# A change to a kernel

A Trainium2 kernel in raw Bass. Each change is traced through the code before it is run; then its result is given, and at the end why.

## The inputs

From the reference program:

~~~python
D_MODEL = 1024
BATCH = 1
SEQ = 256
DEPTH = 1
GRID_W = 64
CTX_LEN = 256
HEAD_DIM = 64
N_Q_HEADS = 8
N_KV_HEADS = 2
Q_GROUP = N_Q_HEADS // N_KV_HEADS
ATT_Q_W = N_Q_HEADS * HEAD_DIM
ATT_KV_W = N_KV_HEADS * HEAD_DIM
Q_BLOCK = 128
ROPE_THETA = 10000.0
ROPE_AXIS_DIM = HEAD_DIM // 2
HY_W = D_MODEL // 4
HY_ORDER = 2
HY_SHORT = 3
HY_BANDS = 16
HY_EMB = 2 * HY_BANDS + 1
HY_FFN = 64
HY_DECAY_TARGET = 1e-2
HY_DECAY_SHORT_PCT = 0.3
HY_DECAY_LONG_PCT = 1.5
FN_GROUPS = 4
FN_GROUP_W = D_MODEL // 16
FN_W = FN_GROUPS * FN_GROUP_W
MIX_W = ATT_Q_W + HY_W + FN_W
N_BRANCH = 3
OFF_Q = 0
OFF_K = OFF_Q + ATT_Q_W
OFF_V = OFF_K + ATT_KV_W
OFF_HY = OFF_V + ATT_KV_W
OFF_FN = OFF_HY + (HY_ORDER + 1) * HY_W
OFF_GATE = OFF_FN + FN_W
IN_W = OFF_GATE + N_BRANCH * D_MODEL
N_EXPERTS = 16
EXPERT_FF = 2 * D_MODEL
CAPACITY_FACTOR = 2
EPS = 1e-6
DEPTH_2 = 2
RWKV_WIDTH = D_MODEL // 4
RWKV_HEADS = RWKV_WIDTH // HEAD_DIM
RWKV_DECAY_LORA = 64
RWKV_ICLR_LORA = 64
MLA_V = 64
def setup_inputs(seed=0):
    out = dict(first_inputs(seed))
    for name, value in second_inputs(seed + 1).items():
        if name != "x":
            out[name + "_2"] = value
    return out
def setup_inputs(seed=0):
    import zlib
    import numpy as np
    out = dict(_drawn_inputs(seed))
    spreads = {}
    factors = {'ctx': 3.986,
     'norm1_g': 5.975,
     'norm2_g': 6.934,
     'q_gain': 8.0,
     'k_gain': 8.0,
     'hy_short_b': 7.852,
     'hy_f_b1': 6.227,
     'hy_f_b2': 5.088,
     'hy_f_freq': 8.0,
     'rwkv_w_up_2': 8.0,
     'rwkv_a_up_2': 3.103,
     'rwkv_k_k_2': 5.522,
     'rwkv_k_a_2': 5.595,
     'rwkv_ln_g_2': 8.0,
     'rwkv_ln_b_2': 8.0,
     'mla_q_norm_g_2': 8.0,
     'mla_kv_norm_g_2': 8.0,
     'ret_gn_g_2': 7.663}
    for name, (base, spread) in spreads.items():
        noise = np.random.default_rng([zlib.crc32(name.encode()), seed]).standard_normal(out[name].shape)
        drawn = base * np.exp(spread * noise) if base else spread * noise
        out[name] = jnp.asarray(drawn.astype(out[name].dtype))
    for name, factor in factors.items():
        out[name] = (out[name] * factor).astype(out[name].dtype)
    return out
~~~

## The kernel

This version passes the check below. Parts that the changes do not touch are left out, as marked.

~~~python
from contextlib import ExitStack
import numpy as np
import concourse.bass as bass
from concourse import mybir
P = 128
D = 1024
KD = D // P
T = 256
NT = T // P
HEAD = 64
E = 16
CAP = 2 * T // E
# ... lines 13 to 27 left out
MUL, ADD, SUB, MAX = ALU.mult, ALU.add, ALU.subtract, ALU.max
def shape_tables():
# ... lines 30 to 39 left out
    swap_mla = np.zeros((P, P))
# ... lines 41 to 114 left out
PACKS = dict(
    mixer_consts=dict(tri=(4, P), level_fwd=(8, P), level_bwd=(8, P), ahead=(NT, T), behind=(NT, T),
                      swap_half=(P,), swap_mla=(P,), swap_kpe=(P,)),
# ... lines 118 to 166 left out
def host_layout(i):
# ... lines 168 to 189 left out
    o["positions"] = np.broadcast_to(i["positions_2"].reshape(1, T), (P, T))
    o["w_ada"] = wide_tiles(i["w_ada_2"], 1024)
    for n in "12":
        wi = i[f"w_ff{n}_in_2"]
        o[f"w_ff{n}"] = np.concatenate([panels(interleave(wi[..., :D_FF], wi[..., D_FF:]), 16),
                                        panels(i[f"w_ff{n}_out_2"], 16)], 1)
# ... lines 196 to 201 left out
    o["vec2"] = np.stack([np.concatenate([
# ... lines 203 to 206 left out
        np.broadcast_to(i["ret_log_rate_2"][l].reshape(1, 8), (P, 8))], 1) for l in range(2)])
# ... lines 208 to 236 left out
        self.ring, self.at, self.cols = ring, 0, cols
# ... lines 238 to 257 left out
def stream(nc, st, ring, src, turns, slots, blk, mm, act=None, dve=None, act_wait=()):
    loaded = [st.sem(f"loaded{u}") for u in range(slots)]
    panel_done = st.sem("panel_done")
# ... lines 261 to 264 left out
    with st.block() as block:
        @block.sync
        def _(sp):
            for u in range(slots):
                sp.dma_start(slot[u], src[u]).then_inc(loaded[u], 16)
            if turns > 1:
                with sp.Fori(1, turns) as i:
                    for u in range(slots):
                        sp.wait_ge(panel_done, i * slots + (u + 1 - slots))
                        sp.dma_start(slot[u], src[i * slots + u]).then_inc(loaded[u], 16)
        @block.tensor
        def _(pe):
            with over(pe, turns) as i:
                i = i if turns > 1 else 0
                for u in range(slots):
# ... lines 280 to 283 left out
                    mm(pe, q, u, slot[u].rearrange("p (b n) -> p b n", n=P)).then_inc(panel_done, 1)
        if act:
            @block.scalar
            def _(sc):
                if not dve:
                    sc.sem_inc(bank_free, 2)
                with over(sc, turns) as i:
                    i = i if turns > 1 else 0
                    for u in range(slots):
                        q = i * slots + u
                        sc.wait_ge(panel_done, q + 1)
                        act(sc, q, u).then_inc(act_done if dve else bank_free, 1)
        if dve:
            @block.vector
            def _(ve):
                ve.sem_inc(bank_free, 2)
                with over(ve, turns) as i:
                    i = i if turns > 1 else 0
                    for u in range(slots):
                        q = i * slots + u
                        ve.wait_ge(act_done if act else panel_done, q + 1)
# ... lines 305 to 342 left out
def load_all(nc, pairs):
    with Stage(nc, "load") as st:
        landed = st.sem("landed")
        with st.block() as block:
            @block.sync
            def _(sp):
                for dst, src in pairs:
                    sp.dma_start(dst, src).then_inc(landed, 16)
                sp.wait_ge(landed, 16 * len(pairs))
# ... lines 352 to 355 left out
        landed, turned, copied = st.sem("landed"), st.sem("turned"), st.sem("copied")
# ... lines 357 to 376 left out
def modulation(nc, st, c, ring, ps, src, n_tiles, cond, which, mod, bias):
    slots, per_tile, width = 8, KD // 2, 3 * P
    rows = st.sb("rows", [P, 2, width])
    loaded = [st.sem(f"loaded{u}") for u in range(slots)]
    panel_done, rows_out, turned, added = (st.sem(k) for k in ("panel_done", "rows_out", "turned", "added"))
# ... lines 382 to 385 left out
    with st.block() as block:
        @block.sync
        def _(sp):
            for u in range(slots):
                sp.dma_start(slot[u], src[u]).then_inc(loaded[u], 16)
            with sp.Fori(1, turns) as i:
                for u in range(slots):
                    sp.wait_ge(panel_done, i * slots + (u + 1 - slots))
                    sp.dma_start(slot[u], src[i * slots + u]).then_inc(loaded[u], 16)
        @block.tensor
        def _(pe):
            with pe.Fori(0, turns) as i:
                for t in range(2):
                    pe.wait_ge(rows_out, i * 2 + (t + 1))
                    for j in range(per_tile):
# ... lines 401 to 407 left out
                        mm.then_inc(panel_done, 1)
# ... lines 409 to 414 left out
        def _(sc):
            sc.sem_inc(rows_out, 2)
            with sc.Fori(0, turns) as i:
                for t in range(2):
                    sc.wait_ge(panel_done, i * slots + (t + 1) * per_tile)
# ... lines 420 to 432 left out
def attention(nc, c, ps, ar, q_of, k_of, v_of, out_of, n_heads, n_keys):
    kt = n_keys // P
    with Stage(nc, "attention") as st:
# ... lines 436 to 440 left out
        scored, lowest, exped, inverted, scaled, turned, copied, mixed, stored = (st.sem(n) for n in (
            "scored", "lowest", "exped", "inverted", "scaled", "turned", "copied", "mixed", "stored"))
        units = [(h, t) for h in range(n_heads) for t in range(NT)]
        with st.block() as block:
# ... lines 445 to 476 left out
            def _(ve):
                def head(u):
# ... lines 479 to 489 left out
                for u in range(len(units) + 1):
                    if u < len(units):
                        head(u)
# ... lines 493 to 519 left out
def rotate(nc, c, ps, x, n, rows, swap, cos, sin):
    with Stage(nc, "rotate") as st:
        turned = st.sb("turned", [rows, n, T])
        swapped, by_sin, by_cos = st.sem("swapped"), st.sem("by_sin"), st.sem("by_cos")
        pairs = (n + 1) // 2
        with st.block() as block:
            @block.tensor
            def _(pe):
                for j in range(pairs):
# ... lines 529 to 532 left out
            def _(ve):
                for j in range(pairs):
                    k = min(2, n - 2 * j)
                    tiles = slice(2 * j, 2 * j + k)
                    ve.wait_ge(swapped, j + 1)
                    ve.tensor_tensor(turned[:, tiles], ps[j][0:rows, 0:k * T].rearrange("p (a b) -> p a b", b=T),
                                     sin.unsqueeze(1).broadcast_to([rows, k, T]), MUL).then_inc(by_sin, 1)
                    ve.tensor_tensor(x[:, tiles], x[:, tiles], cos.unsqueeze(1).broadcast_to([rows, k, T]),
                                     MUL).then_inc(by_cos, 1)
                    ve.wait_ge(by_sin, j + 1)
                    ve.wait_ge(by_cos, j + 1)
                    ve.tensor_tensor(x[:, tiles], x[:, tiles], turned[:, tiles], ADD)
def turn_tokens(nc, c, ps, x_of, n, out_of):
    with Stage(nc, "turn_tiles") as st:
        turned, copied = st.sem("turned"), st.sem("copied")
# ... lines 548 to 575 left out
class LongConv:
    def __init__(self, sems, c, ps, bufs, cst, spec, n, z, bias, gate, out):
        self.c, self.ps, self.cst, self.n, self.z, self.bias, self.gate, self.out = c, ps, cst, n, z, bias, gate, out
        self.turned, self.copied, self.transformed, self.products, self.mixed, self.inverse, self.gated = sems
# ... lines 580 to 605 left out
    def dve_mix(self, ve):
        f1, f2, s, bank = self.f1, self.f2, self.spec, lambda f: self.ps[1 + f][:, 0:T]
        for f in range(2):
            ve.wait_ge(self.transformed, 2 * self.n + f + 1)
            ve.tensor_tensor(f1[:, f], bank(f), s(f), MUL)
            ve.tensor_tensor(f2[:, f], bank(2 + f), s(2 + f), MUL)
            ve.tensor_tensor(f1[:, 2 + f], bank(2 + f), s(4 if f == 0 else 1), MUL)
            ve.tensor_tensor(f2[:, 2 + f], bank(f), s(2 + f), MUL).then_inc(self.products, 1)
# ... lines 614 to 624 left out
def project_in(nc, c, ps, ring, I, xT, ctxT, hT, mod, gain, proj, kv, consts, consts_src):
    with Stage(nc, "project_in") as st:
# ... lines 627 to 630 left out
        slots, turns = 6, 3
        none = [0] * SLOTS
        pairs = proj.rearrange("p (q a) t -> p q (a t)", a=2)
        with st.block() as block:
            @block.sync
            def _(sp):
# ... lines 637 to 641 left out
                with sp.Fori(1, turns) as i:
                    for u in range(slots):
                        sp.wait_ge(d.panel_done, i * slots + (u + 1 - slots))
# ... lines 645 to 661 left out
            def _(sc):
# ... lines 663 to 665 left out
                def take(q, u, func):
                    sc.wait_ge(d.panel_done, q + u + 1)
                    sc.activation(pairs[:, q + u], ps[u % 3], func).then_inc(d.bank_free, 1)
# ... lines 669 to 683 left out
def project_out(nc, c, ps, I, ring, early, late, xT, h, mod, gain, proj, mix, router):
    with Stage(nc, "project_out") as st:
# ... lines 686 to 691 left out
        with st.block() as block:
# ... lines 693 to 699 left out
            def _(pe):
                for q in range(panels):
# ... lines 702 to 710 left out
                    mm.then_inc(d.panel_done, 1)
# ... lines 712 to 717 left out
            def _(ve):
                ve.sem_inc(d.bank_free, 2)
                for q in range(panels):
                    ve.wait_ge(d.panel_done, q + 1)
# ... lines 722 to 734 left out
def prepare_heads(nc, c, ps, ar, cst, vec, q, kv, k_other, v_tok):
# ... lines 736 to 739 left out
    sq, root, turned = ar.take(3, 2 * T), ar.take(3, 2 * T), ar.take(3, 2 * T)
    with Stage(nc, "heads") as st:
        squared, summed, rooted, inverted, scaled, swapped, by_sin, by_cos, rotated, v_turned, other = (
            st.sem(n) for n in ("squared", "summed", "rooted", "inverted", "scaled", "swapped", "by_sin", "by_cos",
                                "rotated", "v_turned", "other"))
        with st.block() as block:
# ... lines 746 to 773 left out
            def _(ve):
# ... lines 775 to 780 left out
                for g, w in enumerate((1, 2, 2)):
                    tiles = lambda a: a[:, 0:w * T].rearrange("p (a b) -> p a b", b=T)
                    wide = lambda a: a.unsqueeze(1).broadcast_to([P, w, T])
                    ve.wait_ge(swapped, g + 1)
                    ve.tensor_tensor(tiles(turned[:, g]), tiles(ps[3 + g]), wide(cst["axial_sin"]), MUL)\
                        .then_inc(by_sin, 1)
                    ve.tensor_tensor(tiles(xs[g]), tiles(xs[g]), wide(cst["axial_cos"]), MUL).then_inc(by_cos, 1)
                    ve.wait_ge(by_sin, g + 1)
                    ve.wait_ge(by_cos, g + 1)
                    ve.tensor_tensor(tiles(xs[g]), tiles(xs[g]), tiles(turned[:, g]), ADD).then_inc(rotated, 1)
# ... lines 791 to 796 left out
        sems = [st.sem(n) for n in ("turned", "copied", "transformed", "products", "mixed", "inverse", "gated")]
# ... lines 798 to 879 left out
def route(nc, c, ps, cst, router, hT, place_of, x_sel, slot, slot_loaded, src):
    with Stage(nc, "route") as st:
# ... lines 882 to 892 left out
        slots = st.sb("slots", [P, CAP])
# ... lines 894 to 896 left out
        logits, highest, exped, shared, turned, chain, placed, placed_t, loaded = (
            st.sem(n) for n in ("logits", "highest", "exped", "shared", "turned", "chain", "placed", "placed_t",
                                "loaded"))
# ... lines 900 to 904 left out
        quads = lambda bank: bank.rearrange("p (k n) -> p k n", n=P)
        with st.block() as block:
# ... lines 907 to 950 left out
            def _(sc):
# ... lines 952 to 959 left out
                for t in range(NT):
                    sc.wait_ge(weighted, t + 1)
                    sc.activation(w_tok[:, t, :, 1:4], w_tok[:, t, :, 0:1].broadcast_to([P, E, 3, CAP]), ACT.Copy)\
# ... lines 963 to 971 left out
            def _(ve):
# ... lines 973 to 996 left out
                for t in range(NT):
                    at = placeT[:, t].unsqueeze(2).broadcast_to([P, E, CAP])
                    ve.tensor_tensor(sel[:, t], at, slots.unsqueeze(1).broadcast_to([P, E, CAP]), ALU.is_equal)\
                        .then_inc(chosen, 1)
                for t in range(NT):
                    ve.wait_ge(chosen, t + 1)
                    ve.tensor_tensor(w_tok[:, t, :, 0], sel[:, t], aff[:, t].unsqueeze(2).broadcast_to([P, E, CAP]),
# ... lines 1004 to 1011 left out
class Rotary:
    def __init__(self, st, cst, positions, tables):
        self.cst, self.positions, self.tables = cst, positions, tables
# ... lines 1015 to 1024 left out
    def vector(self, ve):
# ... lines 1026 to 1028 left out
        for j in range(3):
            link(ve.tensor_scalar(self.ang[:, j, 0], self.pos, self.freq[:, 2 * j:2 * j + 1], None, MUL))
            sine(ve, link, self.ang[:, j, 1], self.ang[:, j, 0], self.tmp, False)
            sine(ve, link, self.tables[:, j, 0], self.ang[:, j, 0], self.tmp, True)
        ve.sem_inc(self.angles, 1)
        ve.wait_ge(self.sines, 1)
        for j in range(3):
            ve.tensor_scalar(self.tables[:, j, 1], self.ang[:, j, 0], self.freq[:, 2 * j + 1:2 * j + 2], None, MUL)
    def scalar(self, sc):
        sc.wait_ge(self.angles, 1)
        for j in range(3):
            sc.activation(self.ang[:, j, 0], self.ang[:, j, 1], ACT.Sin)
            m = sc.activation(self.tables[:, j, 0], self.tables[:, j, 0], ACT.Sin)
        m.then_inc(self.sines, 1)
def experts(nc, c, ps, slot, loaded, src, x_sel, place, xT, gate, cst, positions, tables):
    up_panels, down_panels = KD, 4
    slots, n = len(slot), KD + 4
    with Stage(nc, "experts") as st:
# ... lines 1047 to 1051 left out
        rotary = Rotary(st, cst, positions, tables)
        x_ready, panel_done, silu_done, hid_done, turned, turned_out, y_low, y_high, placed, added = (
            st.sem(k) for k in ("x_ready", "panel_done", "silu_done", "hid_done", "turned", "turned_out", "y_low",
                                "y_high", "placed", "added"))
        xs = x_sel.rearrange("p k (e s) -> p k e s", s=CAP)
        quarter = [slice(g * CAP, (g + 1) * CAP) for g in range(4)]
        with st.block() as block:
            @block.sync
            def _(sp):
                rotary.sync(sp)
                for u in range(slots, n):
                    sp.wait_ge(panel_done, u + 1 - slots)
                    sp.dma_start(slot[u % slots], src[0, u]).then_inc(loaded[u % slots], 16)
                with sp.Fori(1, E) as e:
                    for u in range(n):
                        sp.wait_ge(panel_done, e * n + (u + 1 - slots))
                        sp.dma_start(slot[u % slots], src[e, u]).then_inc(loaded[u % slots], 16)
            @block.tensor
            def _(pe):
                with pe.Fori(0, E) as e:
                    pe.wait_ge(x_ready, e + 1)
                    for u in range(up_panels):
# ... lines 1074 to 1079 left out
                        mm.then_inc(panel_done, 1)
# ... lines 1081 to 1085 left out
                    for s in range(down_panels):
# ... lines 1087 to 1093 left out
                        mm.then_inc(panel_done, 1)
# ... lines 1095 to 1104 left out
            def _(sc):
                def tokens(e):
                    sc.activation(x_cur, xs[:, :, e], ACT.Copy).then_inc(x_ready, 1)
                def middle(e, more):
                    sc.wait_ge(panel_done, e * n + up_panels)
# ... lines 1110 to 1114 left out
                    sc.wait_ge(panel_done, e * n + n)
# ... lines 1116 to 1122 left out
            def _(ve):
                ve.sem_inc(added, 1)
                rotary.vector(ve)
                with ve.Fori(0, E) as e:
                    ve.wait_ge(silu_done, e + 1)
                    ve.tensor_tensor(hid, ps[1], silu, MUL).then_inc(hid_done, 1)
                    ve.wait_ge(panel_done, e * n + n)
# ... lines 1130 to 1137 left out
BLK = 16
SLOTS = 11
SIDE = 4
class Dense:
    def __init__(self, nc, st, c, ring, ps, xT, hT):
        self.c, self.ps, self.xT, self.hT = c, ps, xT, hT
        self.slots = [ring[:, u * BLK * P:(u + 1) * BLK * P] for u in range(SLOTS)]
        self.loaded = [st.sem(f"loaded{u}") for u in range(SLOTS)]
        self.panel_done, self.bank_free, self.silu_done = (st.sem(n) for n in ("panel_done", "bank_free", "silu_done"))
# ... lines 1147 to 1166 left out
    def act_norm(self, sc, m, shift):
        sc.wait_ge(self.summed, 8 * m + 8)
        _, out, bank = self.norm(m)
        if m:
            sc.wait_ge(self.inverted, m)
        sc.activation(self.root, bank[:, 0:T], ACT.Sqrt, bias=self.c["eps"][:, 0:1], scale=1.0 / D)\
# ... lines 1173 to 1185 left out
    def pe_pair(self, pe, i, u, q, loads, m):
# ... lines 1187 to 1195 left out
        mm.then_inc(self.panel_done, 1)
    def act_gate(self, sc, u, q):
        sc.wait_ge(self.panel_done, q + u + 1)
# ... lines 1199 to 1234 left out
def layer_in(nc, st, c, ring, ps, xT, hT, cond, vec, small, mod, gain, proj, consts, vec_src, small_src, consts_src, w_ada, w_ff, w_in):
    d = Dense(nc, st, c, ring, ps, xT, hT)
    side = ring[:, SLOTS * BLK * P:]
    side_loaded = [st.sem(f"side_loaded{u}") for u in range(SIDE)]
    side_done, rows_out, turned, added, gained, vec_here, small_here = (
        st.sem(n) for n in ("side_done", "rows_out", "turned", "added", "gained", "vec_here", "small_here"))
    rows = st.sb("rows", [P, 3, 2 * P])
    side_slots = [side[:, u * BLK * P:(u + 1) * BLK * P] for u in range(SIDE)]
    hid = proj[:, 0:KF]
    head, rest = 8, 28
    beside = [(0, 1), (2,), (3,), (4,), (5,), (6,), (7,), (8,), (9,), (10, 11), ()]
# ... lines 1246 to 1249 left out
    before = [0] * 7 + [1] * 4
    with st.block() as block:
        @block.sync
        def _(sp):
            sp.dma_start(vec, vec_src).then_inc(vec_here, 16)
            for a in range(head):
                if a < SIDE:
# ... lines 1257 to 1280 stand in the diff
                else:
                    sp.wait_ge(d.panel_done, KF + j - 5)
                sp.dma_start(d.slots[j % 6], w_in[j]).then_inc(d.loaded[j % 6], 16)
                if j == 5:
                    sp.wait_ge(side_done, head + rest)
# ... lines 1286 to 1289 left out
        def _(pe):
            def tile_panel(w, j, n):
# ... lines 1292 to 1298 left out
                mm.then_inc(side_done, 1)
# ... lines 1300 to 1307 left out
            for t in range(2):
                for j in range(4):
                    a = 4 * t + j
                    if a < SIDE:
                        pe.wait_ge(side_loaded[a], 16)
                        tile_panel(side_slots[a], j, t)
# ... lines 1314 to 1317 left out
            with pe.Fori(0, 2) as i:
                for u in range(SLOTS):
                    d.pe_pair(pe, i, u, i * SLOTS, before, 0)
                    for n in beside[u]:
                        pe.wait_ge(side_loaded[n % SIDE], i * 48 + 16 * (n // SIDE + 2))
                        tile_panel(side_slots[n % SIDE], n % 4, i * 3 + (2 + n // 4))
                    if u in turns_tile:
                        turn((2 + turns_tile[u]) % 3, i * 3 + (2 + turns_tile[u]))
            for j in range(4):
                n = rest - 4 + j
                pe.wait_ge(side_loaded[n % SIDE], 16 * (n // SIDE + 2))
                tile_panel(side_slots[n % SIDE], j, 8)
            turn(2, 8)
            loads = [b + 2 for b in before]
            d.pe_add(pe, hid, KF, 0, d.panels(0, SLOTS, loads), 1, ready=lambda k: k + 1)
# ... lines 1333 to 1337 left out
        def _(sc):
            sc.sem_inc(rows_out, 1)
            def tile_rows(t, n):
                sc.wait_ge(side_done, n * 4 + 4)
# ... lines 1342 to 1348 left out
            with sc.Fori(0, 2) as i:
                for u in range(SLOTS):
                    d.act_gate(sc, u, i * SLOTS)
# ... lines 1352 to 1356 left out
            pairs = proj.rearrange("p (q a) t -> p q (a t)", a=2)
            with sc.Fori(0, 2) as i:
                for u in range(6):
                    sc.wait_ge(d.panel_done, i * 6 + (KF + u + 1))
                    sc.activation(pairs[:, i * 6 + u], ps[u % 3], ACT.Copy).then_inc(d.bank_free, 1)
        @block.vector
        def _(ve):
# ... lines 1364 to 1376 left out
            with ve.Fori(0, 2) as i:
                for u in range(SLOTS):
                    d.dve_gate(ve, u, i * SLOTS, hid)
# ... lines 1380 to 1390 left out
def layer_out(nc, st, c, ring, ps, xT, hT, mod, gain, mix, hid, out_slots, out_loaded, w_ff):
    d = Dense(nc, st, c, ring, ps, xT, hT)
    none = [0] * SLOTS
    with st.block() as block:
        @block.sync
        def _(sp):
            for u in range(SLOTS):
                sp.dma_start(d.slots[u], w_ff[u]).then_inc(d.loaded[u], 16)
            with sp.Fori(1, 3) as i:
                for u in range(SLOTS):
                    sp.wait_ge(d.panel_done, i * SLOTS + (u + 1 - SLOTS))
                    sp.dma_start(d.slots[u], w_ff[i * SLOTS + u]).then_inc(d.loaded[u], 16)
        @block.tensor
        def _(pe):
            d.pe_add(pe, mix, KD, 0, [(slot, sem, 16) for slot, sem in zip(out_slots, out_loaded)], 0)
            with pe.Fori(0, 2) as i:
                for u in range(SLOTS):
                    d.pe_pair(pe, i, u, i * SLOTS, none, 0)
            d.pe_add(pe, hid, KF, KD, d.panels(0, SLOTS, [2] * SLOTS), ready=lambda k: k + 1)
        @block.scalar
        def _(sc):
            d.act_squares(sc, 0, 0)
            d.act_norm(sc, 0, mod[:, 48:56])
            with sc.Fori(0, 2) as i:
                for u in range(SLOTS):
                    d.act_gate(sc, u, i * SLOTS)
        @block.vector
        def _(ve):
# ... lines 1419 to 1421 left out
            with ve.Fori(0, 2) as i:
                for u in range(SLOTS):
                    d.dve_gate(ve, u, i * SLOTS, hid)
            d.dve_add(ve, KD, gain[:, 4])
class Spectrum:
    def __init__(self, st, c, ps, cst, src, vec, spec):
        self.c, self.ps, self.cst, self.src, self.vec, self.spec = c, ps, cst, src, vec, spec
# ... lines 1429 to 1494 left out
    def dve_window(self, ve):
        for t in range(NT):
            for j in range(2):
                ve.wait_ge(self.filtered, 2 * t + j + 1)
                ve.tensor_tensor(self.filt[:, t, j].rearrange("p (o c) -> p o c", o=2),
                                 self.ps[2 + 2 * t + j].rearrange("p (o c) -> p o c", o=2),
                                 self.window[:, t].unsqueeze(1).broadcast_to([P, 2, T]), MUL)\
# ... lines 1502 to 1510 left out
def front(nc, c, ps, ring, I, cst, vec, cond, xT, ctxT, rows, mod, gain, spec):
    v = lambda k: vec[:, V1[k][0]:V1[k][1]]
    n_slots, per_tile, width, tiles = 8, KD // 2, 3 * P, 4
    cols = 8 * width
    with Stage(nc, "front") as st:
        spectrum = Spectrum(st, c, ps, cst, I["small1"][:, 0:SM1["router"][0]], vec, spec)
        sums = st.sb("sums", [P, width])
        loaded = [st.sem(f"loaded{u}") for u in range(n_slots)]
        landed, turned_x, copied, panel_done, sums_out, turned, added = (
            st.sem(k) for k in ("landed", "turned_x", "copied", "panel_done", "sums_out", "turned", "added"))
# ... lines 1521 to 1524 left out
        with st.block() as block:
            @block.sync
            def _(sp):
# ... lines 1528 to 1532 left out
                for u in range(n_slots):
                    sp.wait_ge(panel_done, u + 1)
                    sp.dma_start(slot[u], I["w_mod"][n_slots + u]).then_inc(loaded[u], 16)
            @block.tensor
            def _(pe):
                def tile(t):
                    if t:
                        pe.wait_ge(sums_out, t)
                    for j in range(per_tile):
# ... lines 1542 to 1548 left out
                        mm.then_inc(panel_done, 1)
# ... lines 1550 to 1573 left out
            def _(sc):
                def tile(t):
                    sc.wait_ge(panel_done, (t + 1) * per_tile)
# ... lines 1577 to 1583 left out
                for t in range(1, tiles):
                    tile(t)
            @block.vector
            def _(ve):
# ... lines 1588 to 1605 left out
                ve.wait_ge(added, tiles)
# ... lines 1607 to 1609 left out
def first_block(nc, c, ps, ring, I, cst, vec, cond, xT, hT, tables):
    v = lambda k: vec[:, V1[k][0]:V1[k][1]]
    h = hT[:, :, 0:T]
    with Stage(nc, "first") as st:
# ... lines 1614 to 1629 left out
        with Stage(nc, "moe") as s2:
# ... lines 1631 to 1635 left out
            experts(nc, c, ps, slot, loaded, I["w_expert"], x_sel, place, xT, mod[:, 40:48, 0], cst, I["positions"],
                    tables)
        norm_modulate(nc, c, ps, [(xT, xT, v("final_g"), None)])
def head_sums(pe, c, bank, x):
    return pe.matmul(bank[:, 0:512], c["ones_head"], x.rearrange("p a b -> p (a b)"), start=True, stop=True)
def mixer_inputs(nc, c, ps, cst, tables, vec, small, proj, b):
# ... lines 1642 to 1651 left out
    with Stage(nc, "mixer_inputs") as st:
        hmu, omu, oka = st.sb("hmu", [P, 9]), st.sb("omu", [P, 9]), st.sb("oka", [P, 2])
        hb = st.sb("hb", [P, 4, NT, 2])
        l_squared, l_summed, l_rooted, l_inverted, l_scaled, l_made, l_out, l_swapped, by_sin, by_cos, turned_kpe = (
            st.sem("l_" + n) for n in ("squared", "summed", "rooted", "inverted", "scaled", "made", "out", "swapped",
                                       "by_sin", "by_cos", "turned_kpe"))
        chain, kept, shifted, up, lifted, opened, keyed, squared, gate_made, v_turned, summed, rooted, halves, exped = (
            st.sem(n) for n in ("chain", "kept", "shifted", "up", "lifted", "opened", "keyed", "squared",
                                "gate_made", "v_turned", "summed", "rooted", "halves", "exped"))
# ... lines 1661 to 1667 stand in the diff
                        mm = pe.matmul(ps[h % 2][0:96, 0:T], w_uq[:, j, h * 96:(h + 1) * 96], proj[:, 9 + j],
                                       start=j == 0, stop=j == 2)
                    mm.then_inc(l_made, 1)
                    if h >= 2:
                        pe.wait_ge(l_out, 2 * (h - 2) + 2)
# ... lines 1673 to 1677 left out
                pe.matmul(ps[7][0:32, 0:T], cst["swap_kpe"][0:32, 0:32], kpe, start=True, stop=True)\
                    .then_inc(l_swapped, 1)
# ... lines 1680 to 1690 left out
                for d in range(2):
                    rows = slice(d * HEAD, (d + 1) * HEAD)
                    for j in range(2):
                        pe.matmul(ps[4 + d][:, j * T:(j + 1) * T], w("w_up")[rows, j * P:(j + 1) * P], zs[rows, 7],
                                  start=True, stop=True)
# ... lines 1696 to 1703 stand in the diff
                                   start=True, stop=True)
                mm.then_inc(gate_made, 1)
                pe.wait_ge(squared, 1)
                head_sums(pe, c, ps[6], b["sq"]).then_inc(summed, 1)
                pe.wait_ge(shifted, 9)
# ... lines 1709 to 1712 left out
                mm.then_inc(v_turned, 1)
                for t in range(NT):
                    pe.wait_ge(l_out, 13 + 2 * t)
                    for j in range(2):
                        mm = pe.matmul(ps[t], proj[:, 12 + j, t * P:(t + 1) * P],
# ... lines 1718 to 1727 stand in the diff
                    sc.wait_ge(l_made, 2 * h + 1)
                    sc.activation(b["q"][:, h], ps[h % 2][0:96, 0:T], ACT.Copy, scale=96 ** -0.5).then_inc(l_out, 1)
                    sc.wait_ge(l_made, 2 * h + 2)
                    sc.activation(b["k"][:, h], ps[2 + h % 2][0:96, 0:T], ACT.Copy).then_inc(l_out, 1)
                sc.activation(b["l_sq"], proj[:, 9:14], ACT.Square).then_inc(l_squared, 1)
# ... lines 1733 to 1759 left out
                for t in range(NT):
                    sc.wait_ge(l_made, 17 + t)
                    sc.activation(b["l_values"][:, t], ps[t], ACT.Copy).then_inc(l_out, 1)
                sc.wait_ge(halves, 1)
                for u in range(4):
                    for n in range(NT):
                        col = slice(n * P, (n + 1) * P)
                        plus, minus = hb[:, u, n, 0:1], hb[:, u, n, 1:2]
                        sc.activation(b["e1"][:, u, col], cx[:, u, col], ACT.Exp, bias=plus, scale=-rate)
                        sc.activation(b["e2"][:, u, col], cs[:, u, col], ACT.Exp, bias=minus, scale=rate)
                        if u < 2:
                            sc.activation(b["e3"][:, u, col], cs[:, u, col], ACT.Exp, bias=plus, scale=-rate)
# ... lines 1772 to 1777 stand in the diff
                link(ve.tensor_scalar(omu, v("mu", 0, 9), -1.0, 1.0, MUL, ADD))
                link(ve.tensor_scalar(oka, v("k_a", 0, 2), -1.0, 1.0, MUL, ADD))
                ve.tensor_copy(near[:, :, 0:1], z[:, :, 1:2])
                ve.tensor_copy(near[:, :, T - 1:T], z[:, :, T - 2:T - 1])
                link(ve.tensor_tensor(near[:, :, 1:T - 1], z[:, :, 0:T - 2], z[:, :, 2:T], ADD))
                ve.wait_ge(l_swapped, 1)
                link(ve.tensor_tensor(b["turned"][0:32, 0], ps[7][0:32, 0:T], tables[0:32, 2, 1], MUL))
                link(ve.tensor_tensor(kpe, kpe, tables[0:32, 2, 0], MUL))
                ve.tensor_tensor(kpe, kpe, b["turned"][0:32, 0], ADD).then_inc(turned_kpe, 1)
# ... lines 1787 to 1797 left out
                    for j in part:
                        ve.wait_ge(kept, order.index(j) + 1)
                        ve.scalar_tensor_tensor(zs[:, j], near[:, j], hmu[:, j:j + 1], zs[:, j], MUL, ADD)\
                            .then_inc(shifted, 1)
                ve.wait_ge(shifted, 9)
# ... lines 1803 to 1808 stand in the diff
                        col = slice(n * P, (n + 1) * P)
                        m = ve.tensor_tensor_scan(cs[:, u, col], b["sw"][:, u, col], c["zeros"], 0.0, ADD, ADD)
                link(m)
                link(ve.tensor_copy(b["tot"], cs.rearrange("p u (n t) -> p u n t", n=NT)[:, :, :, P - 1]))
                link(ve.tensor_tensor(cx, cs, b["sw"], SUB))
# ... lines 1814 to 1823 left out
                for u in range(4):
                    m = ve.tensor_scalar(kmod[:, u], a[:, u], v("k_a", u % 2), oka[:, u % 2:u % 2 + 1], MUL, ADD)
                link(m)
                for d in range(2):
                    u = slice(2 * d, 2 * d + 2)
# ... lines 1829 to 1847 stand in the diff
                    u = slice(2 * d, 2 * d + 2)
                    key, tilde, read = ((e1[:, u], e2[:, u], e3), (e2[:, u], e1[:, u], e2[:, u]))[d]
                    ve.tensor_tensor(b["kh"][:, u], key, kk, MUL)
                    ve.tensor_tensor(b["kt"][:, u], tilde, kmod[:, u], MUL)
                    ve.tensor_tensor(b["bt"][:, u], tilde, a[:, u], MUL)
                    ve.tensor_tensor(b["rh"][:, u], read, r, MUL)
def chunk_products(nc, c, ps, cst, tables, proj, ret_values, b):
    kinds = (("bt", "kh", "abT"), ("kt", "kh", "akT"), ("kt", "rh", "bkT"), ("bt", "rh", "bbT"))
    x = proj[:, 14:18]
    with Stage(nc, "products") as st:
        made, masked, swapped, by_sin, by_cos, v_turned, turned, copied = (
            st.sem(n) for n in ("made", "masked", "swapped", "by_sin", "by_cos", "v_turned", "turned", "copied"))
        with st.block() as block:
            @block.tensor
            def _(pe):
# ... lines 1863 to 1874 left out
                for g in range(4):
                    d, n = g // 2, g % 2
                    col = slice(n * P, (n + 1) * P)
                    for i, (src, dst, _) in enumerate(kinds):
                        for half in range(2):
                            rows = slice(half * HEAD, (half + 1) * HEAD)
                            if g:
                                pe.wait_ge(masked, 8 * (g - 1) + 2 * i + half + 1)
                            elif 2 * i + half < 2:
                                pe.wait_ge(by_sin, 2)
                            elif 2 * i + half < 5:
# ... lines 1886 to 1901 left out
            def _(ve):
                wide = lambda a: a.unsqueeze(1).broadcast_to([P, 2, T])
                sin, cos = tables[:, 0, 1], tables[:, 0, 0]
                for j in range(2):
                    ve.wait_ge(swapped, j + 1)
                    ve.tensor_tensor(b["swapped"][:, 2 * j:2 * j + 2], ps[j].rearrange("p (a b) -> p a b", b=T),
                                     wide(sin), MUL).then_inc(by_sin, 1)
                ve.tensor_tensor(x, x, cos.unsqueeze(1).broadcast_to([P, 4, T]), MUL).then_inc(by_cos, 1)
                ve.wait_ge(by_sin, 2)
                ve.wait_ge(by_cos, 1)
                ve.tensor_tensor(x, x, b["swapped"], ADD)
                for g in range(4):
                    for i, (_, _, res) in enumerate(kinds):
                        mask = cst["tri"][:, g // 2 + (2 if i >= 2 else 0)].unsqueeze(1).broadcast_to([P, 2, P])
# ... lines 1916 to 1920 left out
def invert(nc, c, ps, cst, b, x):
    abT, xt, t1, off = b["abT"], b["xt"], b["t1"], b["off"]
    with Stage(nc, "inverse") as st:
# ... lines 1924 to 1927 left out
        mask = lambda g, k: levels[g // 2][:, k].unsqueeze(1).broadcast_to([P, 4, P])
        bank = lambda i, j: ps[i][:, j * P:(j + 1) * P]
        quad = lambda i: ps[i].rearrange("p (a b) -> p a b", b=P)
        last = 6
        with st.block() as block:
            @block.tensor
            def _(pe):
                def first(i, g):
                    pe.wait_ge(offs, i * 4 + (g - 3))
                    pe.wait_ge(t1_copied, i * 4 + (g - 3))
                    for j in range(4):
                        mm = pe.matmul(bank(g % 2, j), off[:, g, j], x[:, g, j], start=True, stop=True)
                    mm.then_inc(t1_made, 1)
                def second(i, g, both):
                    pe.wait_ge(t1_copied, i * 4 + (g - 1))
                    pe.wait_ge(updated, i * 4 + (g - 1))
                    if both:
                        for j in range(4):
                            pe.matmul(bank(2 + g % 2, j), xt[:, g, j], t1[:, g, j], start=True, stop=True)
                    for j in range(4):
                        mm = pe.matmul(bank(4 + g % 2, j), t1[:, g, j], xt[:, g, j], start=True, stop=True)
# ... lines 1949 to 1955 left out
                for g in range(4):
# ... lines 1957 to 1959 left out
                    for j in range(4):
                        mm = pe.transpose(bank(6 + g % 2, j), xt[:, g, j], c["ident"])
# ... lines 1962 to 1977 left out
            def _(ve):
                for g in range(4):
                    ve.tensor_tensor(xt[:, g], abT[:, g], mask(g, 0), MUL).then_inc(first_off, 1)
                for g in range(4):
                    ve.wait_ge(first_off, g + 1)
                    ve.tensor_tensor(xt[:, g], c["ident"].unsqueeze(1).broadcast_to([P, 4, P]), xt[:, g], SUB)\
# ... lines 1984 to 1996 left out
def read_out(nc, c, ps, cst, vec, proj, ret_values, b, y, ret_y):
# ... lines 1998 to 2001 left out
    with Stage(nc, "read_out") as st:
# ... lines 2003 to 2007 left out
        head = lambda half, pair: slice((2 * pair + half) * HEAD, (2 * pair + half + 1) * HEAD)
        rows_of = lambda half: slice(half * HEAD, (half + 1) * HEAD)
        order = [(0, 0), (1, 1), (0, 1), (1, 0)]
        with st.block() as block:
            @block.tensor
            def _(pe):
# ... lines 2014 to 2027 left out
                for s, (d, n) in enumerate(order):
                    g = 2 * d + n
                    col = slice(n * P, (n + 1) * P)
                    if s >= 2:
                        pe.wait_ge(scaled, 2 * d + 2)
                    for half in range(2):
                        for pair in range(2):
# ... lines 2035 to 2037 left out
                            mm = pe.matmul(o, b["akT"][:, g, 2 * half + pair], v_tok[:, n, head(half, pair)],
# ... lines 2039 to 2051 left out
                    if s < 2:
                        pe.wait_ge(negated, s + 1)
                        for half in range(2):
                            for pair in range(2):
                                ch = slice(pair * P + half * HEAD, pair * P + half * HEAD + HEAD)
                                o = ps[3 + d][rows_of(half), pair * HEAD:(pair + 1) * HEAD]
                                pe.matmul(o, tok[:, 0, d, ch], v_tok[:, n, head(half, pair)], start=True, stop=False)
# ... lines 2059 to 2065 left out
                for n in range(NT):
                    col = slice(n * P, (n + 1) * P)
                    for half in range(2):
                        for pair in range(2):
                            o = ps[5 + n][rows_of(half), pair * P:(pair + 1) * P]
                            for d in range(2):
                                g, j = 2 * d + n, 2 * half + pair
                                pe.matmul(o, v_tok[:, n, head(half, pair)], b["bkT"][:, g, j],
# ... lines 2074 to 2186 left out
def mixers(nc, c, ps, ring, cst, proj, tables, vec, small, mix, slots, loaded, w_out):
    with Stage(nc, "mixers") as st:
# ... lines 2189 to 2201 left out
        mixer_inputs(nc, c, ps, cst, tables, vec, small, proj, b)
# ... lines 2203 to 2211 left out
        chunk_products(nc, c, ps, cst, tables, proj, ret_values, b)
# ... lines 2213 to 2221 left out
        b.update(dict(prod=ar.take(2, T), n_sq=ar.take(2, 2 * T).rearrange("p m (a b) -> p m a b", a=2),
                      n_root=ar.take(2, 2 * T).rearrange("p m (a b) -> p m a b", a=2)))
        finish(nc, c, ps, vec, proj, b, y, ret_y, mix[:, 0:2], mix[:, 6:8], slots, loaded, w_out)
def second_block(nc, c, ps, ring, I, cst, vec1, cond, xT, hT, tables, dbg=None):
    small = ring[:, MIX_COLS:]
    out_at = SLOTS * BLK * P
    with nc.Fori(0, 2) as l, Stage(nc, "layer") as ly:
# ... lines 2229 to 2236 left out
        with Stage(nc, "layer_in") as st:
            layer_in(nc, st, c, ring, ps, xT, hT, cond, vec, small, mod, gain, proj, consts, I["vec2"][l],
                     I["small2"][l], cst["mixer_consts"], I["w_ada"][l], I["w_ff1"][l], I["w_in_2"][l])
        mixers(nc, c, ps, ring, unpack(consts, "mixer_consts"), proj, tables, vec, small, mix, *out_panels, I["w_out_2"][l])
# ... lines 2241 to 2252 left out
RING2_COLS = (SLOTS + SIDE) * BLK * P
# ... lines 2254 to 2265 left out
def program(nc, I, cst, out, dbg=None, first=True):
    with ExitStack() as ctx:
        def sb(name, shape):
            return ctx.enter_context(nc.sbuf_tensor(name, shape, F32))[:]
        ps = [ctx.enter_context(nc.psum_tensor(f"bank{j}", [P, 512], F32))[:] for j in range(8)]
        xT = sb("xT", [P, KD, T])
        tables = sb("tables", [P, 6, T]).rearrange("p (a b) t -> p a b t", a=3)
# ... lines 2273 to 2290 left out
        if first:
            with Stage(nc, "hidden") as st:
                ring = st.sb("ring", [P, RING_COLS])
                first_block(nc, c, ps, ring, I, cst, vec, cond, xT, st.sb("hT", [P, KD, 2 * T]),
                            tables)
        else:
            turn_features(nc, c, ps, [I["x"]], [xT])
        with Stage(nc, "hidden") as st:
            ring = st.sb("ring", [P, RING2_COLS])
            hT = st.sb("hT", [P, KD, T])
            second_block(nc, c, ps, ring, I, cst, vec, cond, xT, hT, tables, dbg)
        store(nc, c, ps, xT, out)
def kernel(**inputs):
# ... lines 2304 to 2306 left out
    tables = shape_tables()
    nc = bacc.Bacc("TRN2", target_bir_lowering=False, num_devices=1)
    arrays, ins, consts = {}, {}, {}
    for group, prefix, aps in ((data, "in_", ins), (tables, "table_", consts)):
# ... lines 2311 to 2317 left out
~~~

## The check

Each version is built for the chip and then run in the instruction-level simulator with its race detector on. The run must end, and the outputs must be finite and agree with the reference within bounds. A version can fail by a data race, a semaphore race, a deadlock, NaN or inf, wrong values, a read of memory that it has not written, or a refusal by the build. The simulator fills memory that was never written with NaN and refuses most reads of bytes that still belong to an earlier tile.

## Change 1, to the kernel above

~~~diff
--- before.py
+++ after.py
@@ -1257,24 +1257,18 @@
                     sp.dma_start(side_slots[a], w_ada[a]).then_inc(side_loaded[a], 16)
                 else:
                     sp.dma_start(d.slots[a + 3], w_ada[a]).then_inc(d.loaded[a + 3], 16)
-            for u in range(7):
-                sp.dma_start(d.slots[u], w_ff[u]).then_inc(d.loaded[u], 16)
-            for n in range(SIDE):
-                sp.wait_ge(side_done, n + 1)
-                sp.dma_start(side_slots[n], w_ada[head + n]).then_inc(side_loaded[n], 16)
-            for u in range(7, SLOTS):
-                sp.wait_ge(side_done, u - 2)
-                sp.dma_start(d.slots[u], w_ff[u]).then_inc(d.loaded[u], 16)
-            for i in range(2):
-                for u in range(SLOTS):
-                    sp.wait_ge(d.panel_done, i * SLOTS + u + 1)
-                    sp.dma_start(d.slots[u], w_ff[(i + 1) * SLOTS + u]).then_inc(d.loaded[u], 16)
-                    for n in beside[u]:
-                        n += i * 12
-                        if n + SIDE < rest:
-                            sp.wait_ge(side_done, head + n + 1)
-                            sp.dma_start(side_slots[n % SIDE], w_ada[head + n + SIDE])\
-                                .then_inc(side_loaded[n % SIDE], 16)
+            for p in range(3 * SLOTS):
+                u = p % SLOTS
+                if p >= SLOTS:
+                    sp.wait_ge(d.panel_done, p - SLOTS + 1)
+                elif p >= 7:
+                    sp.wait_ge(side_done, p - 2)
+                sp.dma_start(d.slots[u], w_ff[p]).then_inc(d.loaded[u], 16)
+                for n in (*beside[u], *((24, 25, 26, 27) if p == 2 * SLOTS - 1 else ())) if p < 2 * SLOTS else ():
+                    n += p // SLOTS * 12 if n < 24 else 0
+                    if n >= SIDE:
+                        sp.wait_ge(side_done, head + n - SIDE + 1)
+                    sp.dma_start(side_slots[n % SIDE], w_ada[head + n]).then_inc(side_loaded[n % SIDE], 16)
             for j in range(12):
                 if j < 6:
                     sp.wait_ge(d.chunk_done, chunks_of(j, KF))
@@ -1661,7 +1655,12 @@
         with st.block() as block:
             @block.tensor
             def _(pe):
+                def latent_swap(j, bank):
+                    pe.matmul(ps[bank][0:96, 0:2 * T], cst["swap_mla"][0:96, 0:96], b["q"][:, 2 * j:2 * j + 2],
+                              start=True, stop=True).then_inc(l_swapped, 1)
                 def latent_head(h):
+                    if h in (4, 5):
+                        pe.wait_ge(by_sin, h - 3)
                     if h >= 2:
                         pe.wait_ge(l_out, 2 * (h - 2) + 1)
                     for j in range(3):
@@ -1696,8 +1695,14 @@
                         mm = pe.matmul(ps[6 + d][:, j * T:(j + 1) * T], w("a_up")[rows, j * P:(j + 1) * P],
                                        zs[rows, 8], start=True, stop=True)
                 mm.then_inc(lifted, 1)
+                for j in range(2):
+                    pe.wait_ge(l_out, 5 + 2 * j)
+                    latent_swap(j, j)
                 for h in range(4, 8):
                     latent_head(h)
+                pe.wait_ge(l_out, 16)
+                for j in (2, 3):
+                    latent_swap(j, j)
                 pe.wait_ge(opened, 1)
                 for j in range(2):
                     mm = pe.matmul(ps[4][:, j * T:(j + 1) * T], w("g_up")[:, j * P:(j + 1) * P], zs[:, 6],
@@ -1718,10 +1723,6 @@
                                        w_ukv[:, j].rearrange("p (h n) -> p h n", n=P)[:, :, HEAD:P],
                                        start=j == 0, stop=j == 1)
                     mm.then_inc(l_made, 1)
-                for j in range(4):
-                    pe.wait_ge(l_out, 17 + j if j < 2 else 16)
-                    pe.matmul(ps[j][0:96, 0:2 * T], cst["swap_mla"][0:96, 0:96], b["q"][:, 2 * j:2 * j + 2],
-                              start=True, stop=True).then_inc(l_swapped, 1)
             @block.scalar
             def _(sc):
                 def latent_out(h):
@@ -1772,6 +1773,20 @@
                 sc.activation(b["ehalf"], hb[:, :, :, 1], ACT.Exp).then_inc(exped, 1)
             @block.vector
             def _(ve):
+                def latent_rotate(pairs):
+                    wide = lambda x: x.unsqueeze(1).broadcast_to([96, 2, T])
+                    for j in pairs:
+                        tiles = slice(2 * j, 2 * j + 2)
+                        ve.wait_ge(l_swapped, 2 + j)
+                        ve.tensor_tensor(b["turned"][:, tiles], ps[j][0:96].rearrange("p (a b) -> p a b", b=T),
+                                         wide(tables[0:96, 1, 1]), MUL).then_inc(by_sin, 1)
+                        ve.tensor_tensor(b["q"][:, tiles], b["q"][:, tiles], wide(tables[0:96, 1, 0]), MUL)\
+                            .then_inc(by_cos, 1)
+                    for j in pairs:
+                        tiles = slice(2 * j, 2 * j + 2)
+                        ve.wait_ge(by_sin, j + 1)
+                        ve.wait_ge(by_cos, j + 1)
+                        ve.tensor_tensor(b["q"][:, tiles], b["q"][:, tiles], b["turned"][:, tiles], ADD)
                 link = Chain(ve, chain)
                 near = b["near"]
                 link(ve.tensor_scalar(hmu, v("mu", 0, 9), 0.5, None, MUL))
@@ -1803,6 +1818,7 @@
                 for j in range(2):
                     link(ve.tensor_scalar(b["kk"][:, j], k[:, j], v("k_k", j), None, MUL))
                 ve.sem_inc(keyed, 1)
+                latent_rotate((0, 1))
                 ve.wait_ge(opened, 1)
                 for u in range(4):
                     for n in range(NT):
@@ -1829,19 +1845,7 @@
                     ve.tensor_tensor(kmod[:, u], kmod[:, u], k, MUL)
                     m = ve.tensor_tensor(a[:, u], a[:, u], kk, MUL)
                 link(m)
-                wide = lambda x: x.unsqueeze(1).broadcast_to([96, 2, T])
-                for j in range(4):
-                    tiles = slice(2 * j, 2 * j + 2)
-                    ve.wait_ge(l_swapped, 2 + j)
-                    ve.tensor_tensor(b["turned"][:, tiles], ps[j][0:96].rearrange("p (a b) -> p a b", b=T),
-                                     wide(tables[0:96, 1, 1]), MUL).then_inc(by_sin, 1)
-                    ve.tensor_tensor(b["q"][:, tiles], b["q"][:, tiles], wide(tables[0:96, 1, 0]), MUL)\
-                        .then_inc(by_cos, 1)
-                for j in range(4):
-                    tiles = slice(2 * j, 2 * j + 2)
-                    ve.wait_ge(by_sin, j + 1)
-                    ve.wait_ge(by_cos, j + 1)
-                    ve.tensor_tensor(b["q"][:, tiles], b["q"][:, tiles], b["turned"][:, tiles], ADD)
+                latent_rotate((2, 3))
                 ve.wait_ge(exped, 1)
                 e1, e2, e3 = b["e1"], b["e2"], b["e3"]
                 for d in range(2):
~~~

### Trace

**Step 1. The diff, hunk by hunk.**
- Hunk 1, `layer_in`, sync engine: the loads of `w_ff` into `d.slots` and of `w_ada` into `side_slots` become one loop over `p` in 0..32. It touches `d.loaded`, `side_loaded`, and waits on `d.panel_done` and `side_done`.
- Hunk 2, `mixer_inputs`, tensor engine: `latent_swap(j, bank)` is defined, and `latent_head` waits on `by_sin` for heads 4 and 5.
- Hunk 3: swaps 0 and 1 go before heads 4 to 7, into banks 0 and 1; swaps 2 and 3 go after head 7, into banks 2 and 3.
- Hunk 4: the old swap loop of four leaves, with its waits `17 + j if j < 2 else 16`.
- Hunk 5: `latent_rotate(pairs)` is defined on the vector engine, over `b["turned"]`, `b["q"]`, `by_sin`, `by_cos`.
- Hunk 6: `latent_rotate((0, 1))` is called after `keyed`.
- Hunk 7: the old rotation of four pairs leaves and `latent_rotate((2, 3))` stands there.

**Step 2. Loads of `w_ff` in hunk 1.** For p = 0..6 the `w_ff` load has no wait of its own, as before. For p = 7 the wait is `side_done` 5, for p = 10 it is 8. Slots 7 to 10 held `w_ada[4..7]` through `d.slots[a + 3]`, and tile a ends at `side_done` a + 1, so p = 7 needs 5 and p = 10 needs 8. These agree. For p = 11 the wait is `panel_done` 1, for p = 21 it is 11, and for p = 32 it is 22. The old form gave `i * SLOTS + u + 1`, which is 1, 11 and 22 at the same panels.

**Step 3. Loads of the side slots in hunk 1, first trips.** Before the loop the sync engine issues `sp.dma_start(side_slots[a], w_ada[a]).then_inc(side_loaded[a], 16)` for a = 0..3. At p = 0, `beside[0]` is (0, 1). For n = 0 the test `if n >= SIDE:` is 0 >= 4, false, so no wait is issued, and `w_ada[8]` is sent to `side_slots[0]`. The same holds for n = 1 at p = 0, n = 2 at p = 1 and n = 3 at p = 2.

The removed code had `sp.wait_ge(side_done, n + 1)` in front of these four loads. Does another wait cover them? The waits at p = 7 and later come after them in program order. At p = 0, 1 and 2 neither branch of `if p >= SLOTS` / `elif p >= 7` is taken. The printed code from the first load of `side_slots[a]` to p = 2 holds only DMA starts on this queue. Nothing there waits for `side_loaded` or `side_done`.

**Step 4. What the missing wait leaves open.** The tensor engine runs `pe.wait_ge(side_loaded[a], 16)` and then `tile_panel(side_slots[a], j, t)`, which reads the slot and increments `side_done`. The load of `w_ada[8]` into slot 0 is ordered neither after that read nor after the landing of `w_ada[0]`.

The Trainium skill, in its DMA page, says that two DMAs through one engine and queue are not ordered in their writes, and that the completion semaphore is the only ordering. So two writes to `side_slots[0]` are unordered, and so are the second write and the matmul read. Slots 1 to 3 have the same defect.

The semaphore also suffers. The first wait for 16 on `side_loaded[0]` can be met by increments of both DMAs, because both can be in flight. The same page warns that intermediate values from two DMAs sharing one semaphore do not show which has landed. The later value, `i * 48 + 16 * (n // SIDE + 2)` = 32 at n = 0, is still the total of both.

**Step 5. Could the omission stall instead?** At p = 3, n = 4 waits `side_done` 8 + 4 - 4 + 1 = 9, which is the end of tile n = 0 in trip u = 0. That trip needs `w_ff[0]` and `side_slots[0]`, both issued already. At p = 9, n = 10 and 11 wait for 15 and 16, the tiles n = 6 and 7 of u = 5 and 6, whose panels went out at p = 5 and 6. At p = 11, n = 12 and 13 wait for 17 and 18, tiles 8 and 9 of u = 7 and 8. At p = 21, n = 24..27 wait for 29..32, tiles 20..23, the last of them at u = 9 of the second trip, whose panel is p = 20. None of these waits on a panel not yet issued, so no cycle shows among the printed lines.

**Step 6. Swaps 0 and 1, hunks 2 and 3.** Swap 0 writes `ps[0]` after `l_out` 5. Head h gives `l_out` 2h + 1 for q, so 5 is head 2's q, the last reader of bank 0. It also covers q of heads 0 and 1, which the swap reads. Swap 1 waits for 7, which is head 3's q from bank 1. Heads 4 and 5 reuse banks 0 and 1 only after `by_sin` 1 and 2, and these come from the vector reads of `ps[j][0:96]`. The bank reuse is closed by `pe.wait_ge(by_sin, h - 3)`.

**Step 7. Swaps 2 and 3.** They write banks 2 and 3 after `l_out` 16, which includes head 7's k from bank 3 and head 6's k from bank 2. The values products use `ps[t]` for t = 0 and 1, after 13 and 15, the q reads of heads 6 and 7. The old waits for 17 and 18 guarded banks 0 and 1 against the values evacuation. Swaps 0 and 1 now precede those products, so these waits are no longer required.

**Step 8. Vector calls.** `l_swapped` 1 is the `kpe` swap, so `2 + j` names swap j, in the order 0, 1, 2, 3 on the tensor queue. `by_sin` and `by_cos` reach j + 1 in the same order. `b["turned"][0:32, 0]` was read by the earlier `kpe` addition; linked vector work stands between that and the new write. The scalar lines around `latent_out(4)` and later are left out, so the full chain between engines cannot be closed here. Operands are the former ones: fp32 with one PSUM input, 96 partitions starting at 0.

**Step 9. Weighing.** `layer_in` runs before `mixers`, so the first fault met is in hunk 1. The four unguarded loads overwrite side slots whose first load and first matmul read are not ordered before them, on every schedule. The semaphore ambiguity on `side_loaded` comes from the same omission and is the nearest rival label. Stale or mixed weights could give wrong values, but the detector should speak first. The forecast is a data race on `side_slots`.

Verdict before the run: it fails with a data race (chance of passing: 3 in 100).

### Result

The version failed with a data race.

~~~text
RaceCondition: Single-core race (core 0)
WRITE(hidden_16_ring) without proper synchronization with prior op WRITE(hidden_16_ring) that updates layer_in_18_side_loaded0 to 16, but this WRITE only waited on layer_in_18_side_loaded0 >= 0 since its last clear or decrement (2 increments before that are not counted). Both are SDMA packets (numbered per (queue, engine) ring, over the whole run, in the order their producers registered them): prior is packets on HWDGE queue of SP (qSPDynamicHW) engines 0,1,2,3,4,5,6,7,8,9,10,11,12,13,14,15 (#252 on engine 0); current is packets on HWDGE queue of SP (qSPDynamicHW) engines 0,1,2,3,4,5,6,7,8,9,1 [cut]
Prior Instruction I-3062 :  SP DMACopy out=[dt.float32@hidden_16_ring_set+22528:[[30720, 128], [1, 2048]], R64[SP_bcreg0_lo:SP_bcreg0_hi]] in=[dt.float32@in_w_ada_set:R[SP_tmp_3060][[2048, 128], [1, 2048]], R64[SP_bcreg0_lo:SP_bcreg0_hi]] queue=qSPDynamicHW mode=Copy oob_is_err=True cce_op=AluOpType.bypass single_packet=False ant_dge_precooked=True  update:S[layer_in_18_side_loaded0]+=16
Current Instruction I-3107 :  SP DMACopy out=[dt.float32@hidden_16_ring_set+22528:[[30720, 128], [1, 2048]], R64[SP_bcreg0_lo:SP_bcreg0_hi]] in=[dt.float32@in_w_ada_set:R[SP_tmp_3105][[2048, 128], [1, 2048]], R64[SP_bcreg0_lo:SP_bcreg0_hi]] queue=qSPDynamicHW mode=Copy oob_is_err=True cce_op=AluOpType.bypass single_packet=False ant_dge_precooked=True  update:S[layer_in_18_side_loaded0]+=16
~~~

## Trying a fix

Steps 3 and 4 found it: prior I-3062 and current I-3107 both write `hidden_16_ring` at +22528, the current one having waited only for `layer_in_18_side_loaded0` >= 0. Side loads with n below `SIDE` need back their `side_done` n + 1, for all four slots.

~~~diff
--- before.py
+++ after.py
@@ -1267,6 +1267,5 @@
                 for n in (*beside[u], *((24, 25, 26, 27) if p == 2 * SLOTS - 1 else ())) if p < 2 * SLOTS else ():
                     n += p // SLOTS * 12 if n < 24 else 0
-                    if n >= SIDE:
-                        sp.wait_ge(side_done, head + n - SIDE + 1)
+                    sp.wait_ge(side_done, head + n - SIDE + 1 if n >= SIDE else n + 1)
                     sp.dma_start(side_slots[n % SIDE], w_ada[head + n]).then_inc(side_loaded[n % SIDE], 16)
             for j in range(12):
~~~

Each of the four reloads now follows the `tile_panel` read of its slot, and that read follows the first landing, so both writes and both increments are ordered. The waits at p = 0 to 2 need only tiles 0 to 3, whose panels are already issued, so a stall is unlikely. The remaining risk is in `mixer_inputs`: the new wait for `l_out` 16, and earlier writes of `turned`, meet left-out lines. Chance of passing: 85 in 100.

The patched version passed the check.

The run confirms that the four waits close the reported race and that no further fault shows in the simulator; the patched version was not run on a chip. It cures the fault. The four waits also put `w_ff[1]` to `w_ff[3]` behind waits for `side_done`; `w_ff[4]` to `w_ff[6]` already stood behind the waits for 9, 10 and 11 in change 1. The removed code sent all seven of these first panels before its first wait for `side_done`. The `mixer_inputs` hunks were not tested alone.

## Why change 1 failed

The deciding rule is in the Trainium skill's DMA page: DMAs on one queue are not ordered in their writes, and the completion semaphore is what orders them. Before the change `sp.wait_ge(side_done, n + 1)` protected these four loads, because the tensor engine raises that count after its wait for the first landing and its read. A chip could give wrong values: the bytes may land in either order, or before the matmul reads `w_ada[0]`.

The trace in hindsight. Steps 3 and 4 decided it, and both hold.

The message settles the write-write pair for slot 0. It does not report the matmul read or slots 1 to 3, which rest on the code. Step 8 left the chain through `latent_out` open on left-out lines; the patched version keeps those hunks unchanged and passed, so in the simulator they are clean.

To carry over. When separate load loops are merged into one, list each removed wait and check that every first refill of a slot is still ordered after the previous load's reader; a condition that skips the wait for early indices is right only if nothing was loaded there before or if something else already gives that order.
